# A change to a kernel

A Trainium2 kernel in Tile for eight cores. Each change is traced through the code before it is run; then its result is given, and at the end why.

## The inputs

From the reference program:

~~~python
D_MODEL = 1024
BATCH = 1
SEQ = 256
DEPTH = 1
ATTN_HEADS = 8
ATTN_WIDTH = D_MODEL // 2
ATTN_HEAD_DIM = ATTN_WIDTH // ATTN_HEADS
MLSTM_HEADS = 4
MLSTM_WIDTH = D_MODEL - ATTN_WIDTH
MLSTM_HEAD_DIM = MLSTM_WIDTH // MLSTM_HEADS
IN_COLS = 3 * ATTN_WIDTH + 2 * MLSTM_WIDTH
CONV_WIDTH = 4
MLSTM_CHUNK = 64
MOBA_BLOCK = 256
MOBA_TOPK = 3
MOBA_QCHUNK = 32
D_FF = ((8 * D_MODEL // 3 + 127) // 128) * 128
N_MOD = 9
EPS = 1e-6
kernel_name = 'hymba_moba_mlstm_macaron_adaln'
_first_inputs = setup_float32
_narrow_inputs = setup_float32
~~~

The reference program's inputs, by name, type and shape, before any split over the cores:

~~~text
x: bfloat16 [1, 256, 1024]
c: bfloat16 [1, 1024]
w_ada: bfloat16 [1, 1024, 9216]
b_ada: bfloat16 [1, 9216]
ffn1_norm: bfloat16 [1, 1024]
ffn1_w_gate: bfloat16 [1, 1024, 2816]
ffn1_w_up: bfloat16 [1, 1024, 2816]
ffn1_w_down: bfloat16 [1, 2816, 1024]
mix_norm: bfloat16 [1, 1024]
w_in: bfloat16 [1, 1024, 2560]
conv_w: bfloat16 [1, 4, 512]
conv_b: bfloat16 [1, 512]
w_q_m: bfloat16 [1, 4, 128, 128]
w_k_m: bfloat16 [1, 4, 128, 128]
w_v_m: bfloat16 [1, 4, 128, 128]
w_if: bfloat16 [1, 1536, 8]
b_if: bfloat16 [1, 8]
mlstm_norm: bfloat16 [1, 512]
mlstm_skip: bfloat16 [1, 512]
attn_norm: bfloat16 [1, 512]
w_out: bfloat16 [1, 1024, 1024]
ffn2_norm: bfloat16 [1, 1024]
ffn2_w_gate: bfloat16 [1, 1024, 2816]
ffn2_w_up: bfloat16 [1, 1024, 2816]
ffn2_w_down: bfloat16 [1, 2816, 1024]
final_norm: bfloat16 [1024]
~~~

## The kernel

This version passes the check below.

~~~python
import math
from concourse import bass, mybir
BF = mybir.dt.bfloat16
FH = mybir.dt.float16
F32 = mybir.dt.float32
I32 = mybir.dt.int32
AF = mybir.ActivationFunctionType
ALU = mybir.AluOpType
AX = mybir.AxisListType
ET = mybir.EngineType
ALL = ("core_a", "core_b", "hbm")
HEAD = ("core_a", "core_b")
EPS = 1e-6
PIECES = ((0, 4), (4, 6), (6, 8))
FFN_IN = ((0, 2), (2, 4), (4, 8))
MIX_IN = ((0, 2), (2, 6), (6, 8))
def input_shard_spec():
    return {
        "x": (None, ALL, None),
        "c": (None, ALL),
        "w_ada": (None, ALL, None),
        "ffn1_w_gate": (None, None, ALL),
        "ffn1_w_up": (None, None, ALL),
        "ffn1_w_down": (None, ALL, None),
        "ffn2_w_gate": (None, None, ALL),
        "ffn2_w_up": (None, None, ALL),
        "ffn2_w_down": (None, ALL, None),
        "conv_w": (None, None, HEAD),
        "conv_b": (None, HEAD),
        "w_q_m": (None, HEAD, None, None),
        "w_k_m": (None, HEAD, None, None),
        "w_v_m": (None, HEAD, None, None),
        "w_if": (None, HEAD, None),
        "mlstm_norm": (None, HEAD),
        "mlstm_skip": (None, HEAD),
    }
def kernel(tc, ins, outs):
    nc = tc.nc
    G = [list(range(8))]
    V, S, PE, GP, SP = nc.vector, nc.scalar, nc.tensor, nc.gpsimd, nc.sync
    def after(dma, ev):
        tc.add_manual_dep(dma.ins, ev.ins.name, mybir.DependencyInfo(mybir.DependencyClass.Sync, mybir.DependencyReason.DATA), reason="load order")
    with (
        tc.sbuf_pool(name="sb", bufs=1) as sb,
        tc.psum_pool(name="pa", bufs=8) as pa,
    ):
        def ps(name):
            return pa.tile([128, 512], F32, name=name, tag="a")
        def pst(name, dt=BF):
            return pa.tile([128, 1024], dt, name=name, tag="a")
        def T(name, shape, dt=F32):
            return sb.tile(list(shape), dt, name=name)
        ag1 = T("ag1", [128, 8, 16])
        ag2 = T("ag2", [128, 8, 8])
        ag3 = T("ag3", [128, 8, 16])
        ag4 = T("ag4", [128, 8, 24])
        ag5 = T("ag5", [128, 8, 8])
        h1a = [T(f"h1{a}", [128, 8, 32 * (b - a)], FH) for a, b in FFN_IN]
        r1 = [T(f"r1{i}", [128, 8, 32 * (b - a)], BF) for i, (a, b) in enumerate(PIECES)]
        h2a = [T(f"h2{a}", [128, 8, 32 * (b - a)], FH) for a, b in MIX_IN]
        gr = T("gr", [128, 8, 4])
        mixar = T("mixar", [128, 4, 32], BF)
        mixmr = T("mixmr", [128, 8, 32], BF)
        h3a = [T(f"h3{a}", [128, 8, 32 * (b - a)], BF) for a, b in FFN_IN]
        r2 = [T(f"r2{i}", [128, 8, 32 * (b - a)], BF) for i, (a, b) in enumerate(PIECES)]
        yall = [T(f"yall{h}", [32, 8, 256], BF) for h in "abcd"]
        shared = [ag1, ag2, ag3, ag4, ag5, *h1a, *r1, *h2a, gr, mixar, mixmr, *h3a, *r2, *yall]
        ct = T("ct", [128, 1], BF)
        ada = T("ada", [128, 9216], BF)
        rows = T("rows", [80, 128], BF)
        wg1, wu1, wg2, wu2 = (T(n, [128, 8, 352], BF) for n in ("wg1", "wu1", "wg2", "wu2"))
        wd1, wd2 = (T(n, [128, 3, 1024], BF) for n in ("wd1", "wd2"))
        win = T("win", [128, 8, 448], BF)
        woa = T("woa", [128, 4, 1024], BF)
        wom = T("wom", [128, 4, 1024], BF)
        xown = T("xown", [32, 1024], BF)
        wqkv = T("wqkv", [128, 3, 128], BF)
        rows2 = T("rows2", [31, 128], BF)
        an = T("an", [128, 4], BF)
        wif = T("wif", [128, 3, 8], BF)
        bif = T("bif", [1, 8], BF)
        with (
            tc.collective(replica_groups=G, shared_outs=[t[:] for t in shared], sems=len(shared)) as cc,
            tc.manual_schedule(engines={ET.PE, ET.Activation, ET.DVE, ET.Pool, ET.SP}),
        ):
            sems = dict(zip([id(t) for t in shared], cc.sems))
            def exchange(dst, src, repeat=None, rearrange=None, sizes=None):
                kw = dict(repeat=repeat) if repeat else dict(rearrange=rearrange)
                s = sems[id(dst)]
                n = cc.remote_dma_broadcast_einops(dst[:], src, remote_sem=s, sizes=sizes, **kw)
                cc.wait_inc(s, n, acquire=[dst[:]])
            def allgather(dst, src):
                exchange(dst, src, repeat="R p f -> S p R f")
            def alltoall(dst, src):
                exchange(dst, src, rearrange="R p S f -> S p R f")
            wa = ins["w_ada"][0]
            def ld(dst, src, ev=None, eng=SP):
                d = eng.dma_start(out=dst, in_=src)
                if ev is not None:
                    after(d, ev)
                return d
            def kp(src):
                return src.rearrange("(k p) f -> p k f", p=128)
            def ld_ada(c0, c1, ev=None):
                ld(ada[:, c0 * 128:c1 * 128], wa[:, c0 * 128:c1 * 128], ev)
            def ld_down(dst, src, ev=None):
                ld(dst[:, 0:2, :], kp(src[0][0:256, :]), ev)
                ld(dst[0:96, 2, :], src[0][256:352, :], ev)
            S.preload_act_table_set("natural_log_exp_and_others")
            ld_ada(0, 16)
            ld(ct[:], ins["c"][0].rearrange("(p o) -> p o", o=1), eng=S)
            ld(xown[:], ins["x"][0])
            ld(rows[0:72, :], ins["b_ada"][0].rearrange("(r f) -> r f", f=128), eng=S)
            ld(rows[72:80, :], ins["ffn1_norm"][0].rearrange("(r f) -> r f", f=128), eng=S)
            wgs, wus = kp(ins["ffn1_w_gate"][0]), kp(ins["ffn1_w_up"][0])
            ld(wg1[:, 0:4], wgs[:, 0:4])
            ld(wif[:], ins["w_if"][0].rearrange("(w p) g -> p w g", p=128))
            ld(wu1[:, 0:2], wus[:, 0:2])
            ident = T("ident", [128, 128], BF)
            identh = T("identh", [128, 128], FH)
            identf = T("identf", [128, 128])
            onesb = T("onesb", [128, 128], BF)
            onesf = T("onesf", [128, 256])
            tri = T("tri", [128, 256])
            ntri = T("ntri", [128, 256])
            mask = T("mask", [128, 256], BF)
            maskT = T("maskT", [128, 384], BF)
            xm = T("xm", [128, 260], FH)
            nonesb = T("nonesb", [1, 128], BF)
            trib = T("trib", [128, 256], BF)
            ntrib = T("ntrib", [128, 256], BF)
            vm = T("vm", [128, 2, 129], BF)
            zrow = T("zrow", [1, 256])
            epst = T("epst", [128, 1])
            lneps = T("lneps", [128, 1])
            dummy = T("dummy", [128, 256], BF)
            V.memset(dummy[:], 0.0)
            GP.memset(ident[:], 0.0)
            GP.affine_select(ident[:], ident[:], pattern=[[1, 128]], compare_op=ALU.not_equal, fill=1.0, base=0, channel_multiplier=-1)
            V.memset(epst[:], EPS)
            V.memset(lneps[:], math.log(EPS))
            V.memset(onesb[:], 1.0)
            V.memset(onesf[:], 1.0)
            V.memset(mask[:], 0.0)
            V.memset(maskT[:], 0.0)
            V.memset(xm[:, 0:4], 0.0)
            V.memset(vm[:, :, 128:129], 1.0)
            V.memset(zrow[:], 0.0)
            V.memset(nonesb[:], -1.0)
            V.memset(ntri[:], -1.0)
            GP.affine_select(tri[:], onesf[:], pattern=[[1, 256]], compare_op=ALU.is_ge, fill=0.0, base=0, channel_multiplier=-1)
            GP.affine_select(ntri[:], ntri[:], pattern=[[1, 256]], compare_op=ALU.is_ge, fill=0.0, base=0, channel_multiplier=-1)
            GP.affine_select(mask[:, 128:256], mask[:, 128:256], pattern=[[-1, 128]], compare_op=ALU.is_ge, fill=1e30, base=0, channel_multiplier=1)
            GP.affine_select(maskT[:, 0:128], maskT[:, 0:128], pattern=[[1, 128]], compare_op=ALU.is_ge, fill=-1e30, base=0, channel_multiplier=-1)
            GP.affine_select(maskT[:, 256:384], maskT[:, 256:384], pattern=[[1, 128]], compare_op=ALU.is_ge, fill=-1e30, base=0, channel_multiplier=-1)
            V.tensor_copy(identh[:], ident[:])
            V.tensor_copy(identf[:], ident[:])
            V.tensor_copy(trib[:], tri[:])
            V.tensor_copy(ntrib[:], ntri[:])
            def warm(n):
                p = ps("warm")
                for _ in range(n):
                    PE.matmul(p[:, 0:256], lhsT=dummy[:, 0:128], rhs=dummy[:], start=True, stop=True)
            def rsqrt(nm, src, scale, shape):
                x, y = T(nm + "x", shape), T(nm + "y", shape)
                S.activation(x[:], src, AF.Ln, scale=scale, bias=epst[0:shape[0], :])
                S.activation(y[:], x[:], AF.Exp, scale=-0.5)
                return y
            mods = T("mods", [128, 72])
            cons = T("cons", [128, 80])
            def ada_mm(c0, c1, nm, copy):
                p = ps(nm + "p")
                n = c1 - c0
                for j in range(n):
                    PE.matmul(p[:, j:j + 1], lhsT=ada[:, (c0 + j) * 128:(c0 + j + 1) * 128], rhs=ct[:], start=True, stop=True)
                snd = T(nm + "s", [128, n])
                return copy(snd[:], p[:, 0:n]), snd
            def ada_piece(c0, c1, dst, nm, copy):
                e, snd = ada_mm(c0, c1, nm, copy)
                allgather(dst, snd[:])
                return e
            def ada_red(c0, c1, src, nm):
                t = T(nm + "t", [128, c1 - c0])
                V.tensor_reduce(t[:], src[:].rearrange("p r c -> p c r"), axis=AX.X, op=ALU.add)
                return t
            def ada_add(c0, c1, t):
                V.tensor_tensor(mods[:, c0:c1], t[:], cons[:, c0:c1], ALU.add)
            def ada_sum(c0, c1, src, nm):
                ada_add(c0, c1, ada_red(c0, c1, src, nm))
            def norm_scale(nm, sc_col, norm):
                t = T(nm, [128, 8])
                V.scalar_tensor_tensor(t[:], in0=mods[:, sc_col:sc_col + 8], scalar=1.0, in1=norm, op0=ALU.add, op1=ALU.mult)
                return t
            ss = T("ss", [32, 2])
            junk = T("junk", [32, 1024], BF)
            warm(12)
            S.activation(junk[:, 0:384], xown[:, 0:384], AF.Square, accum_out=ss[:, 0:1])
            V.scalar_tensor_tensor(junk[:, 384:1024], in0=xown[:, 384:1024], scalar=1.0, in1=xown[:, 384:1024], op0=ALU.mult, op1=ALU.mult, accum_out=ss[:, 1:2])
            ev1, ad1s = ada_mm(0, 16, "ad1", S.copy)
            allgather(ag1, ad1s[:])
            ld(wg1[:, 4:8], wgs[:, 4:8], ev1)
            for j, n in enumerate(("w_q_m", "w_k_m", "w_v_m")):
                ld(wqkv[:, j, :], ins[n][0, 0])
            V.tensor_tensor(ss[:, 0:1], ss[:, 0:1], ss[:, 1:2], ALU.add)
            rst = rsqrt("n1", ss[:, 0:1], 1.0 / 1024, [32, 1])
            warm(4)
            tpc = pst("consT")
            PE.transpose(tpc[:, 0:80], rows[:], ident[0:80, 0:80])
            V.tensor_copy(cons[:], tpc[:, 0:80])
            dg1 = T("dg1", [32, 32], FH)
            V.tensor_scalar(dg1[:], identh[0:32, 0:32], rst[:, 0:1], None, op0=ALU.mult)
            warm(4)
            xT = [ps("xTa"), ps("xTb")]
            for k in range(8):
                PE.matmul(xT[k % 2][:, k * 32:(k + 1) * 32], lhsT=xown[:, k * 128:(k + 1) * 128], rhs=dg1[:], start=True, stop=True)
            warm(7)
            ada_sum(0, 16, ag1, "ad1")
            A1 = norm_scale("A1", 8, cons[:, 72:80])
            for q, (a, b) in enumerate(FFN_IN):
                o = T(f"n1h{q}", [128, 32 * (b - a)], FH)
                for k in range(a, b):
                    src = xT[k % 2][:, k * 32:(k + 1) * 32]
                    dst = o[:, (k - a) * 32:(k - a) * 32 + 32]
                    if k % 2 == 0:
                        V.tensor_scalar(dst, src, A1[:, k:k + 1], mods[:, k:k + 1], op0=ALU.mult, op1=ALU.add)
                    else:
                        evh = S.activation(dst, src, AF.Identity, scale=A1[:, k:k + 1], bias=mods[:, k:k + 1])
                allgather(h1a[q], o[:])
            S.preload_act_table_set("silu_and_others")
            ld(wu1[:, 2:4], wus[:, 2:4], evh)
            ld_ada(16, 24, evh)
            ld(wu1[:, 4:8], wus[:, 4:8], evh)
            ld_down(wd1, ins["ffn1_w_down"], evh)
            def chunk(t, pieces, k):
                for q, (a, b) in enumerate(pieces):
                    if a <= k < b:
                        return t[q][:, :, (k - a) * 32:(k - a) * 32 + 32]
            FT = ((0, 128), (128, 128), (256, 96))
            def ffn(nm, rhs, wg, wu, wd, gcol, recv, mid=None, post=None, halves=((0, 8),)):
                act = T(nm + "act", [128, 3, 256], BF)
                sg = T(nm + "sg", [128, 3, 256])
                hg = T(nm + "hg", [128, 8])
                def half_gate():
                    V.tensor_scalar(hg[:], mods[:, gcol:gcol + 8], 1.0, 0.5, op0=ALU.add, op1=ALU.mult)
                pg = [ps(nm + "pg") for _ in FT]
                for a, b in FFN_IN:
                    for i, (f0, fs) in enumerate(FT):
                        for k in range(a, b):
                            PE.matmul(pg[i][0:fs, 0:256], lhsT=wg[:, k, f0:f0 + fs], rhs=rhs(k), start=k == 0, stop=k == 7)
                        if b == 8:
                            S.activation(sg[0:fs, i, :], pg[i][0:fs, 0:256], AF.Silu)
                S.preload_act_table_set("natural_log_exp_and_others")
                pu = {}
                for a, b in halves:
                    for i, (f0, fs) in enumerate(FT):
                        if a == 0:
                            pu[i] = ps(nm + "pu")
                        for k in range(a, b):
                            PE.matmul(pu[i][0:fs, 0:256], lhsT=wu[:, k, f0:f0 + fs], rhs=rhs(k), start=k == 0, stop=k == 7)
                        if a == 0 and i == 1 and mid:
                            mid()
                        if b == 8:
                            V.tensor_tensor(act[0:fs, i, :], sg[0:fs, i, :], pu[i][0:fs, 0:256], ALU.mult)
                            post(i, half_gate)
                part = [T(f"{nm}part{i}", [128, 8, 32 * (b - a)], BF) for i, (a, b) in enumerate(PIECES)]
                pd = {}
                def down(d, i):
                    f0, fs = FT[i]
                    if d not in pd:
                        pd[d] = [ps(nm + "pd") for _ in range(2 if d == 7 else 1)]
                    n = 256 // len(pd[d])
                    for j, p in enumerate(pd[d]):
                        PE.matmul(p[:, 0:n], lhsT=wd[0:fs, i, d * 128:(d + 1) * 128], rhs=act[0:fs, i, j * n:(j + 1) * n], start=i == 0, stop=i == 2)
                for i in range(2):
                    for d in range(3):
                        down(d, i)
                for d in range(3):
                    down(d, 2)
                for q, (a, b) in enumerate(PIECES):
                    for d in range(a, b):
                        if d >= 3:
                            for i in range(3):
                                down(d, i)
                        m = 8 // len(pd[d])
                        for j, p in enumerate(pd[d]):
                            o = part[q][:, j * m:(j + 1) * m, (d - a) * 32:(d - a) * 32 + 32]
                            pv = p[:, 0:32 * m].rearrange("p (s t) -> p s t", t=32)
                            if (d + (j == 0 and m == 4)) % 2:
                                e = V.tensor_scalar(o, pv, hg[:, d:d + 1], None, op0=ALU.mult)
                            else:
                                S.activation(o, pv, AF.Copy, scale=hg[:, d:d + 1])
                    alltoall(recv[q], part[q][:])
                return e
            def recv_sum(p, recv):
                for r in range(8):
                    PE.matmul(p, lhsT=ident[:], rhs=recv[:, r, :], start=False, stop=r == 7, skip_group_check=True)
            def b3(ap, n=4):
                return ap.unsqueeze(2).to_broadcast([128, n, 32])
            def r3(t, n=4):
                return t[:].unsqueeze(1).to_broadcast([128, n, 32])
            def k3(ap):
                return ap.rearrange("p (k t) -> p k t", t=32)
            class Norm:
                def __init__(self, nm):
                    self.nm = nm
                    self.sq = T(nm + "sq", [128, 256], BF)
                    self.u = T(nm + "u", [128, 256])
                    self.p = ps(nm + "ss")
                def square(self, src, a, b):
                    S.activation(self.sq[:, a * 32:b * 32], src, AF.Square)
                def sum(self, a, b):
                    for k in range(a, b):
                        PE.matmul(self.p[:, 0:32], lhsT=onesb[:], rhs=self.sq[:, k * 32:(k + 1) * 32], start=k == 0, stop=k == 7)
                def scale(self, src, A, a, b):
                    V.tensor_tensor(k3(self.u[:, a * 32:b * 32]), k3(src), b3(A[:, a:b], b - a), ALU.mult)
                def finish(self):
                    self.r = rsqrt(self.nm, self.p[:, 0:32], 1.0 / 1024, [128, 32])
            def norm_send(n, dst, pieces, dt, sh=None):
                n.finish()
                S.preload_act_table_set("silu_and_others")
                o = [T(f"{n.nm}h{q}", [128, 32 * (b - a)], dt) for q, (a, b) in enumerate(pieces)]
                def mul(q, out):
                    a, b = pieces[q]
                    return V.tensor_tensor(k3(out), k3(n.u[:, a * 32:b * 32]), r3(n.r, b - a), ALU.mult)
                def add(q):
                    a, b = pieces[q]
                    return V.tensor_tensor(k3(o[q][:]), k3(n.u[:, a * 32:b * 32]), b3(mods[:, sh + a:sh + b], b - a), ALU.add)
                if sh is None:
                    for q in range(3):
                        e = mul(q, o[q][:])
                        allgather(dst[q], o[q][:])
                else:
                    for q in range(2):
                        mul(q, n.u[:, pieces[q][0] * 32:pieces[q][1] * 32])
                    for q in range(2):
                        add(q)
                        allgather(dst[q], o[q][:])
                    mul(2, n.u[:, pieces[2][0] * 32:pieces[2][1] * 32])
                    e = add(2)
                    allgather(dst[2], o[2][:])
                return e
            vec = T("vec", [128, 31])
            diag = T("diag", [128, 4, 128], BF)
            wT = T("wT", [128, 3, 128], BF)
            wif16 = T("wif16", [128, 3, 16], BF)
            b16 = T("b16", [1, 16], BF)
            wgate = T("wgate", [128, 32], BF)
            bgate = T("bgate", [128, 16])
            w16 = wif16[:].rearrange("p w (h d g) -> p w h d g", h=4, d=2)
            wv8 = wif[:].rearrange("p w (g h) -> p w h g", g=2)
            bi16 = b16[:].rearrange("p (h d g) -> p h d g", h=4, d=2)
            bi8 = bif[:].rearrange("p (g h) -> p h g", g=2)
            pid = SP.partition_id()
            wi = kp(ins["w_in"][0])
            def ld_win(c0, n, off, ev=None):
                ld(win[:, :, c0:c0 + n], wi[:, :, bass.ds(off, n)], ev)
            ld(bif[:], ins["b_if"][0:1, :], evh, eng=GP)
            ld(rows2[0:4, :], ins["conv_w"][0], eng=GP)
            ld(rows2[4:5, :], ins["conv_b"][0:1, :], eng=GP)
            ld(rows2[5:6, :], ins["mlstm_skip"][0:1, :], eng=GP)
            ld(rows2[6:7, :], ins["mlstm_norm"][0:1, :], eng=GP)
            for i, n in enumerate(("mix_norm", "ffn2_norm")):
                ld(rows2[7 + 8 * i:15 + 8 * i, :], ins[n][0].rearrange("(r f) -> r f", f=128), eng=GP)
            ld(rows2[23:31, :], ins["final_norm"].rearrange("(r f) -> r f", f=128), eng=GP)
            ld(an[:], ins["attn_norm"][0].rearrange("(q c) -> q c", c=4), eng=GP)
            def f1_mid():
                ev = ada_piece(16, 24, ag2, "ad2", V.tensor_copy)
                ld_ada(24, 40, ev)
                ld_win(0, 128, 1536 + (pid // 2) * 128)
            red2 = []
            def f1_post(i, half_gate):
                if i == 1:
                    red2.append(ada_red(16, 24, ag2, "ad2"))
                if i == 2:
                    ada_add(16, 24, red2[0])
                    half_gate()
            def f2_post(i, half_gate):
                if i == 0:
                    ada_sum(64, 72, ag5, "ad5")
                    half_gate()
            ev2 = ffn("f1", lambda k: chunk(h1a, FFN_IN, k), wg1, wu1, wd1, 16, r1, mid=f1_mid, post=f1_post, halves=((0, 4), (4, 8)))
            ld_win(320, 128, 2048 + (pid // 2) * 128, ev2)
            ld_win(128, 64, pid * 64)
            ada_piece(24, 40, ag3, "ad3", V.tensor_copy)
            tp, tp2 = pst("prep"), pst("prep2")
            PE.transpose(tp2[:, 0:31], rows2[:], ident[0:31, 0:31])
            V.tensor_copy(vec[:], tp2[:, 0:31])
            for d in range(2):
                for w in range(3):
                    V.tensor_copy(w16[:, w, :, d, :], wv8[:, w])
                V.tensor_scalar(bi16[:, :, d, :], bi8, 0.25, None, op0=ALU.mult)
            ada_sum(24, 40, ag3, "ad3")
            A2 = norm_scale("A2", 32, vec[:, 7:15])
            sh2, bsh = T("sh2", [128, 8], FH), T("bsh", [128, 3])
            V.tensor_copy(sh2[:], mods[:, 24:32])
            x1 = T("x1", [128, 256])
            x1p = [ps(f"f1pr{q}")[:, 0:32 * (b - a)] for q, (a, b) in enumerate(PIECES)]
            n2 = Norm("n2")
            for q, (a, b) in enumerate(PIECES):
                for k in range(a, b):
                    PE.matmul(x1p[q][:, (k - a) * 32:(k - a) * 32 + 32], lhsT=xown[:, k * 128:(k + 1) * 128], rhs=ident[0:32, 0:32], start=k == a, stop=False, skip_group_check=True)
            for q, (a, b) in enumerate(PIECES):
                recv_sum(x1p[q], r1[q])
                n2.square(x1p[q], a, b)
                n2.scale(x1p[q], A2, a, b)
            n2.sum(*PIECES[0])
            n2.sum(*PIECES[1])
            for j in range(3):
                PE.transpose(tp[:, j * 128:(j + 1) * 128], wqkv[:, j, :], ident[:])
            n2.sum(*PIECES[2])
            ev3 = norm_send(n2, h2a, MIX_IN, FH)
            ld_win(192, 64, 1024 + pid * 64, ev3)
            ld_win(256, 64, 512 + pid * 64)
            woas = ins["w_out"][0][0:512, :].rearrange("(q c) f -> q c f", c=4)
            ld(woa[:, 0:2], woas[:, 0:2])
            pw = ps("pwc")
            def shift_bias(j, c0):
                for k in range(8):
                    PE.matmul(pw[:, 48 + j:49 + j], lhsT=win[:, k, c0:c0 + 128], rhs=sh2[:, k:k + 1], start=k == 0, stop=k == 7)
            PE.matmul(pw[:, 32:48], lhsT=onesb[0:1, :], rhs=b16[:], start=True, stop=True)
            shift_bias(0, 0)
            warm(14)
            S.copy(bsh[:, 0:1], pw[:, 48:49])
            S.copy(bgate[:], pw[:, 32:48])
            S.copy(wT[:].rearrange("p a b -> p (a b)"), tp[:, 0:384])
            for q, (a, b) in enumerate(PIECES):
                S.copy(x1[:, a * 32:b * 32], x1p[q])
            for j in range(4):
                V.tensor_scalar(diag[:, j, :], ident[:], vec[:, j:j + 1], None, op0=ALU.mult)
            def proj(p, c0, n, ks=range(8)):
                for k in ks:
                    PE.matmul(p[0:n, 0:256], lhsT=win[:, k, c0:c0 + n], rhs=chunk(h2a, MIX_IN, k), start=k == 0, stop=k == 7)
            p_x, p_z, p_c, p_g, p_qv = (ps(n) for n in ("p_x", "p_z", "p_c", "p_g", "p_qv"))
            proj(p_x, 0, 128, range(0, 2))
            proj(p_z, 320, 128, range(0, 2))
            shift_bias(2, 320)
            proj(p_x, 0, 128, range(2, 8))
            S.copy(bsh[:, 2:3], pw[:, 50:51])
            V.tensor_scalar(xm[:, 4:260], p_x[:, 0:256], bsh[:, 0:1], None, op0=ALU.add)
            proj(p_z, 320, 128, range(2, 8))
            PE.matmul(pw[:, 0:16], lhsT=wT[:, 0, :], rhs=wif16[:, 0, :], start=True, stop=False)
            PE.matmul(pw[:, 0:16], lhsT=wT[:, 1, :], rhs=wif16[:, 1, :], start=False, stop=True)
            PE.matmul(pw[:, 16:32], lhsT=wT[:, 2, :], rhs=wif16[:, 2, :], start=True, stop=True)
            S.copy(wgate[:], pw[:, 0:32])
            for j in range(4):
                PE.matmul(p_c[:, 0:256], lhsT=diag[:, j, :], rhs=xm[:, 1 + j:257 + j], start=j == 0, stop=j == 3)
            xc, zs = T("xc", [128, 256], BF), T("zs", [128, 256])
            S.activation(zs[:], p_z[:, 0:256], AF.Silu, bias=bsh[:, 2:3])
            S.activation(xc[:], p_c[:, 0:256], AF.Silu, bias=vec[:, 4:5])
            S.preload_act_table_set("natural_log_exp_and_others")
            for t in range(2):
                PE.matmul(p_g[:, t * 16:(t + 1) * 16], lhsT=xm[:, 4 + t * 128:132 + t * 128], rhs=wgate[:, 16:32], start=t == 0, stop=False, skip_group_check=True)
            shift_bias(1, 128)
            proj(p_qv, 128, 128, range(0, 4))
            for t in range(2):
                PE.matmul(p_g[:, t * 16:(t + 1) * 16], lhsT=xc[:, t * 128:(t + 1) * 128], rhs=wgate[:, 0:16], start=False, stop=t == 1, skip_group_check=True)
            gs = T("gs", [128, 8, 4])
            ev4 = V.tensor_tensor(gs[:].rearrange("p s (t g) -> p t s g", t=2), p_g[:, 0:32].rearrange("p (t s g) -> p t s g", t=2, s=8), bgate[:].rearrange("p (s g) -> p s g", g=2).unsqueeze(1).to_broadcast([128, 2, 8, 2]), ALU.add)
            alltoall(gr, gs[:])
            ld_ada(40, 64, ev4)
            ld(woa[:, 2:4], woas[:, 2:4])
            ld(wom[:], kp(ins["w_out"][0][512:1024, :]), ev4)
            proj(p_qv, 128, 128, range(4, 8))
            qv = T("qv", [128, 256], BF)
            V.tensor_copy(bsh[:, 1:2], pw[:, 49:50])
            p_k, p_m, p_vm, p_W = ps("p_k"), ps("p_m"), ps("p_vm"), ps("p_W")
            kT = T("kT", [64, 256], BF)
            PE.matmul(p_m[:, 0:256], lhsT=wqkv[:, 0, :], rhs=xc[:], start=True, stop=True)
            PE.matmul(p_m[:, 256:512], lhsT=wqkv[:, 1, :], rhs=xc[:], start=True, stop=True)
            proj(p_k, 256, 64, range(0, 4))
            zn, zsn = T("zn", [128, 256], BF), T("zsn", [128, 256], BF)
            GP.tensor_scalar(zsn[:], zs[:], vec[:, 6:7], None, op0=ALU.mult)
            GP.tensor_scalar(zn[:], xc[:], vec[:, 5:6], None, op0=ALU.mult)
            GP.tensor_tensor(zn[:], zn[:], zs[:], ALU.mult)
            g4 = T("g4", [128, 2, 2])
            ab, el, acol = (T(n, [128, 2]) for n in ("ab", "el", "acol"))
            mnh, mnl, elh, ell, ih = (T(n, [128, 2], FH) for n in ("mnh", "mnl", "elh", "ell", "ih"))
            V.tensor_reduce(g4[:].rearrange("p a b -> p (a b)"), gr[:].rearrange("p (r d) f -> p d f r", d=2)[:, 0], axis=AX.X, op=ALU.add)
            fcol, icol = g4[:, :, 1], g4[:, :, 0]
            S.activation(ab[:], fcol, AF.Abs)
            S.activation(ab[:], ab[:], AF.Exp, scale=-1.0)
            S.activation(elh[:], ab[:], AF.Ln, bias=1.0)
            S.activation(el[:], ab[:], AF.Ln, bias=1.0)
            V.tensor_scalar(mnh[:], fcol, 0.0, None, op0=ALU.min)
            V.tensor_copy(ih[:], icol)
            V.tensor_scalar(qv[:], p_qv[:, 0:256], bsh[:, 1:2], None, op0=ALU.add)
            V.scalar_tensor_tensor(mnl[:], in0=fcol, scalar=0.0, in1=mnh[:], op0=ALU.min, op1=ALU.subtract)
            qm, km = T("qm", [128, 256], BF), T("km", [128, 256], BF)
            S.activation(km[:], p_m[:, 256:512], AF.Copy, scale=128.0 ** -0.5)
            S.copy(qm[:], p_m[:, 0:256])
            tz = pst("zsT")
            zsT = T("zsT", [128, 2, 128], BF)
            p_r, p_F = ps("p_r"), ps("p_F")
            p_s = [ps("p_s0"), ps("p_s1")]
            def row(lhsT, rhs, start, stop):
                PE.matmul(p_r[0:1, 0:256], lhsT=lhsT[:, 0:1], rhs=rhs[:, 0:256], start=start, stop=False, skip_group_check=True)
                PE.matmul(p_r[0:1, 128:256], lhsT=lhsT[:, 1:2], rhs=rhs[:, 0:128], start=False, stop=stop, skip_group_check=True)
            def col(m, rhs, start, stop):
                PE.matmul(p_F[:, 0:2], lhsT=m[:, 0:128], rhs=rhs[:], start=start, stop=False, skip_group_check=True)
                PE.matmul(p_F[:, 1:2], lhsT=m[:, 128:256], rhs=rhs[:, 0:1], start=False, stop=stop, skip_group_check=True)
            def score(t):
                n = 128 * (t + 1)
                PE.matmul(p_s[t][:, 0:n], lhsT=ident[:], rhs=mask[:, 256 - n:256], start=True, stop=False)
                PE.matmul(p_s[t][:, 0:n], lhsT=qv[0:64, t * 128:(t + 1) * 128], rhs=kT[:, 0:n], start=False, stop=True)
            mx, rsum = T("mx", [128, 2]), T("rsum", [128, 2])
            prob = T("prob", [128, 2, 256], BF)
            def row_max(t):
                V.tensor_reduce(mx[:, t:t + 1], p_s[t][:, 0:128 * (t + 1)], axis=AX.X, op=ALU.min)
            def softmax_exp(t):
                n = 128 * (t + 1)
                S.activation(prob[:, t, 0:n], p_s[t][:, 0:n], AF.Exp, scale=-1.0, bias=mx[:, t:t + 1], accum_out=rsum[:, t:t + 1])
            dgr = T("dgr", [128, 2, 128], FH)
            row(mnh, ntrib, True, False)
            for t in range(2):
                PE.matmul(p_r[0:1, t * 128:t * 128 + 128], lhsT=ih[:, t:t + 1], rhs=ident[:], start=False, stop=False, skip_group_check=True)
            proj(p_k, 256, 64, range(4, 6))
            row(elh, trib, False, True)
            proj(p_k, 256, 64, range(6, 8))
            for t in range(2):
                PE.matmul(p_vm[:, t * 128:(t + 1) * 128], lhsT=xm[:, 4 + t * 128:132 + t * 128], rhs=wqkv[:, 2, :], start=True, stop=True)
            PE.matmul(p_W[:, 0:384], lhsT=ident[:], rhs=maskT[:], start=True, stop=False, skip_group_check=True)
            V.tensor_tensor(ell[:], el[:], elh[:], ALU.subtract)
            V.tensor_scalar(kT[:], p_k[0:64, 0:256], -0.125, None, op0=ALU.mult)
            col(trib, mnh, True, False)
            col(trib, mnl, False, False)
            col(ntrib, elh, False, False)
            col(ntrib, ell, False, True)
            score(0)
            mrow = T("mrow", [1, 256], BF)
            V.tensor_tensor_scan(mrow[:], p_r[0:1, 0:256], zrow[:], 0.0, ALU.max, ALU.max)
            V.tensor_tensor(acol[:], icol, p_F[:, 0:2], ALU.subtract)
            row_max(0)
            V.tensor_copy(vm[:, :, 0:128], p_vm[:, 0:256].rearrange("p (a b) -> p a b", a=2))
            tv = pst("vT")
            p_ms = ps("p_ms")
            PE.matmul(p_W[:, 0:256], lhsT=nonesb[:], rhs=mrow[:], start=False, stop=False, skip_group_check=True)
            PE.matmul(p_W[:, 256:384], lhsT=nonesb[:], rhs=mrow[:, 128:256], start=False, stop=True, skip_group_check=True)
            PE.matmul(p_ms[:, 0:256], lhsT=km[:, 0:128], rhs=qm[:], start=True, stop=True)
            PE.matmul(p_ms[:, 256:384], lhsT=km[:, 128:256], rhs=qm[:, 128:256], start=True, stop=True)
            score(1)
            for t in range(2):
                PE.matmul(p_F[:, t:t + 1], lhsT=mrow[:, t * 128:t * 128 + 128], rhs=onesb[0:1, 0:1], start=False, stop=True, skip_group_check=True)
            for t in range(2):
                PE.transpose(tv[:, t * 64:(t + 1) * 64], qv[64:128, t * 128:(t + 1) * 128], ident[64:128, 64:128])
            for t in range(2):
                PE.transpose(tz[:, t * 128:(t + 1) * 128], zsn[:, t * 128:(t + 1) * 128], ident[:])
            v = T("v", [128, 2, 64], BF)
            W, em2 = T("W", [128, 384]), T("em2", [128, 2])
            S.activation(W[:, 0:256], p_W[:, 0:256], AF.Exp, bias=acol[:, 0:1])
            S.activation(W[:, 256:384], p_W[:, 256:384], AF.Exp, bias=acol[:, 1:2])
            softmax_exp(0)
            sT = T("sT", [128, 384], BF)
            V.tensor_tensor(sT[:, 0:256], p_ms[:, 0:256], W[:, 0:256], ALU.mult)
            V.tensor_tensor(sT[:, 256:384], p_ms[:, 256:384], W[:, 256:384], ALU.mult)
            row_max(1)
            softmax_exp(1)
            S.activation(em2[:], p_F[:, 0:2], AF.Exp, scale=-2.0, bias=lneps[:])
            V.tensor_copy(zsT[:].rearrange("p a b -> p (a b)"), tz[:, 0:256])
            V.reciprocal(rsum[:, 0:1], rsum[:, 0:1])
            GP.tensor_scalar(dgr[:, 0, :], identh[:], rsum[:, 0:1], None, op0=ALU.mult)
            p_n = [ps("p_n0"), ps("p_n1")]
            PE.matmul(p_n[0][:, 0:129], lhsT=sT[:, 0:128], rhs=vm[:, 0, :], start=True, stop=True)
            PE.matmul(p_n[1][:, 0:129], lhsT=sT[:, 128:256], rhs=vm[:, 0, :], start=True, stop=False)
            PE.matmul(p_n[1][:, 0:129], lhsT=sT[:, 256:384], rhs=vm[:, 1, :], start=False, stop=True)
            p_ad = ps("ad4p")
            st6, mv, d2, dsq = T("st6", [128, 2, 6]), T("mv", [128, 2, 2]), T("d2", [128, 2]), T("dsq", [128, 2])
            def ad4(a, b):
                for j in range(a, b):
                    PE.matmul(p_ad[:, j:j + 1], lhsT=ada[:, (40 + j) * 128:(41 + j) * 128], rhs=ct[:], start=True, stop=True)
            ad4(0, 20)
            V.bn_stats(st6[:, 0, :], p_n[0][:, 0:128])
            V.tensor_copy(v[:].rearrange("p a b -> p (a b)"), tv[:, 0:128])
            V.reciprocal(rsum[:, 1:2], rsum[:, 1:2])
            V.bn_stats(st6[:, 1, :], p_n[1][:, 0:128])
            V.tensor_scalar(dgr[:, 1, :], identh[:], rsum[:, 1:2], None, op0=ALU.mult)
            tpp = ps("probT")
            PE.matmul(tpp[:, 0:128], lhsT=prob[:, 0, 0:128], rhs=dgr[:, 0, :], start=True, stop=True)
            PE.matmul(tpp[:, 128:256], lhsT=prob[:, 1, 0:128], rhs=dgr[:, 1, :], start=True, stop=True)
            PE.matmul(tpp[:, 256:384], lhsT=prob[:, 1, 128:256], rhs=dgr[:, 1, :], start=True, stop=True)
            ad4(20, 24)
            for t in range(2):
                S.activation(dsq[:, t:t + 1], p_n[t][:, 128:129], AF.Square, scale=EPS ** 0.5)
            for t in range(2):
                V.bn_aggr(mv[:, t, :], st6[:, t, :])
            for t in range(2):
                V.scalar_tensor_tensor(d2[:, t:t + 1], in0=dsq[:, t:t + 1], scalar=em2[:, t:t + 1], in1=mv[:, t, 1:2], op0=ALU.max, op1=ALU.add)
            prT = T("prT", [128, 384], BF)
            S.copy(prT[:], tpp[:, 0:384])
            lnl, rl = T("lnl", [128, 2]), T("rl", [128, 2])
            S.activation(lnl[:], d2[:], AF.Ln)
            S.activation(rl[:], lnl[:], AF.Exp, scale=-0.5)
            ad4s = T("ad4s", [128, 24])
            S.copy(ad4s[:], p_ad[:, 0:24])
            allgather(ag4, ad4s[:])
            nz = T("nz", [128, 2, 128])
            for t in range(2):
                V.scalar_tensor_tensor(nz[:, t, :], in0=p_n[t][:, 0:128], scalar=mv[:, t, 0:1], in1=zsT[:, t, :], op0=ALU.subtract, op1=ALU.mult)
            p_o = ps("p_o")
            PE.matmul(p_o[0:64, 0:256], lhsT=v[:, 0, :], rhs=prT[:, 0:256], start=True, stop=False)
            PE.matmul(p_o[0:64, 128:256], lhsT=v[:, 1, :], rhs=prT[:, 256:384], start=False, stop=True)
            hn = T("hn", [128, 2, 128], BF)
            mixa, mixm = T("mixa", [64, 256], BF), T("mixm", [128, 256], BF)
            S.copy(mixa[:], p_o[0:64, 0:256])
            exchange(mixar, mixa[:].rearrange("p (s t) -> p s t", s=8), rearrange="R (p c) S f -> S (R p) c f", sizes=dict(c=4))
            tpn = [ps("hnT0"), ps("hnT1")]
            for t in range(2):
                PE.matmul(tpn[t][:, 0:128], lhsT=ident[:], rhs=zn[:, t * 128:t * 128 + 128], start=True, stop=False)
            for t in range(2):
                V.tensor_scalar(hn[:, t, :], nz[:, t, :], rl[:, t:t + 1], None, op0=ALU.mult)
            for t in range(2):
                PE.matmul(tpn[t][:, 0:128], lhsT=hn[:, t, :], rhs=ident[:], start=False, stop=True)
            V.tensor_copy(mixm[:, 0:128], tpn[0][:, 0:128])
            ev5 = S.copy(mixm[:, 128:256], tpn[1][:, 0:128])
            alltoall(mixmr, mixm[:].rearrange("p (s t) -> p s t", s=8))
            ld_ada(64, 72, ev5)
            ld(wg2[:], kp(ins["ffn2_w_gate"][0]), ev5)
            ld(wu2[:], kp(ins["ffn2_w_up"][0]), ev5)
            oan = T("oan", [128, 4, 32], BF)
            sqa = T("sqa", [128, 128], BF)
            V.tensor_tensor(oan[:], mixar[:], an[:].unsqueeze(2).to_broadcast([128, 4, 32]), ALU.mult)
            S.activation(k3(sqa[:]), mixar[:], AF.Square)
            ada_sum(40, 64, ag4, "ad4")
            g2p = T("g2p", [128, 8])
            V.tensor_scalar(g2p[:], mods[:, 40:48], 1.0, None, op0=ALU.add)
            A3 = norm_scale("A3", 56, vec[:, 15:23])
            p_a = ps("p_a")
            p_wa = [ps("p_wa0"), ps("p_wa1")]
            p_wm = [ps("p_wm0"), ps("p_wm1")]
            pre, x2 = T("pre", [128, 256]), T("x2", [128, 256])
            sl = [slice(0, 128), slice(128, 256)]
            def w_att(h):
                for d in range(4 * h, 4 * h + 4):
                    o = (d % 4) * 32
                    for c in range(4):
                        PE.matmul(p_wa[h][:, o:o + 32], lhsT=woa[:, c, d * 128:(d + 1) * 128], rhs=oan[:, c, :], start=c == 0, stop=c == 3)
            def w_mem(h):
                for d in range(4 * h, 4 * h + 4):
                    o = (d % 4) * 32
                    for r in range(4):
                        PE.matmul(p_wm[h][:, o:o + 32], lhsT=wom[:, r, d * 128:(d + 1) * 128], rhs=mixmr[:, 2 * r, :], start=r == 0, stop=r == 3)
            for c in range(4):
                PE.matmul(p_a[:, 0:32], lhsT=onesb[:], rhs=sqa[:, c * 32:(c + 1) * 32], start=c == 0, stop=c == 3)
            w_att(0)
            w_att(1)
            ra = rsqrt("na", p_a[:, 0:32], 1.0 / 512, [128, 32])
            for h in range(2):
                V.tensor_tensor(k3(pre[:, sl[h]]), k3(p_wa[h][:, 0:128]), r3(ra), ALU.mult)
            w_mem(0)
            w_mem(1)
            n3 = Norm("n3")
            y0, y1 = T("y0", [128, 128]), T("y1", [128, 128])
            for d in range(4):
                S.activation(y0[:, d * 32:d * 32 + 32], p_wm[0][:, d * 32:d * 32 + 32], AF.Copy, scale=g2p[:, d:d + 1])
            _, ad5s = ada_mm(64, 72, "ad5", S.copy)
            for h in range(2):
                V.tensor_tensor(k3(pre[:, sl[h]]), k3(pre[:, sl[h]]), b3(g2p[:, h * 4:h * 4 + 4]), ALU.mult)
            V.tensor_tensor(pre[:], pre[:], x1[:], ALU.add)
            V.tensor_tensor(x2[:, sl[0]], pre[:, sl[0]], y0[:], ALU.add)
            n3.square(x2[:, sl[0]], 0, 4)
            V.tensor_tensor(k3(y1[:]), k3(p_wm[1][:, 0:128]), b3(g2p[:, 4:8]), ALU.mult)
            n3.scale(x2[:, sl[0]], A3, 0, 4)
            V.tensor_tensor(x2[:, sl[1]], pre[:, sl[1]], y1[:], ALU.add)
            n3.square(x2[:, sl[1]], 4, 8)
            n3.scale(x2[:, sl[1]], A3, 4, 8)
            n3.sum(0, 4)
            warm(2)
            n3.sum(4, 8)
            ev7 = norm_send(n3, h3a, FFN_IN, BF, 48)
            allgather(ag5, ad5s[:])
            warm(12)
            ld_down(wd2, ins["ffn2_w_down"], ev7)
            ffn("f2", lambda k: chunk(h3a, FFN_IN, k), wg2, wu2, wd2, 64, r2, post=f2_post)
            sq = T("sq", [128, 256], BF)
            u = T("u", [128, 256], BF)
            p_t = ps("p_t")
            tp = [pst("yTa"), pst("yTb")]
            def fin_sum(a, b):
                for k in range(a, b):
                    PE.matmul(p_t[0:32, 0:1], lhsT=sq[:, k * 32:(k + 1) * 32], rhs=onesb[:, 0:1], start=k == 0, stop=k == 7)
            def fin_tr(a, b):
                for k in range(a, b):
                    PE.transpose(tp[k // 4][0:32, (k % 4) * 128:(k % 4) * 128 + 128], u[:, k * 32:(k + 1) * 32], ident[:])
            pf = [ps(f"f2p{q}") for q in range(len(PIECES))]
            for q, (a, b) in enumerate(PIECES):
                PE.matmul(pf[q][:, 0:32 * (b - a)], lhsT=identf[:], rhs=x2[:, a * 32:b * 32], start=True, stop=False, skip_group_check=True)
            for q, (a, b) in enumerate(PIECES):
                w = 32 * (b - a)
                sl = slice(a * 32, b * 32)
                p = pf[q]
                recv_sum(p[:, 0:w], r2[q])
                S.activation(sq[:, sl], p[:, 0:w], AF.Square)
                V.tensor_tensor(k3(u[:, sl]), k3(p[:, 0:w]), b3(vec[:, 23 + a:23 + b], b - a), ALU.mult)
            fin_sum(*PIECES[0])
            fin_sum(*PIECES[1])
            fin_tr(*PIECES[0])
            fin_sum(*PIECES[-1])
            fin_tr(*PIECES[1])
            fin_tr(*PIECES[2])
            rf = rsqrt("nf", p_t[0:32, 0:1], 1.0 / 1024, [32, 1])
            yt = [T(f"yt{h}", [32, 256], BF) for h in range(4)]
            for h in (0, 2, 1, 3):
                src = tp[h // 2][0:32, (h % 2) * 256:(h % 2) * 256 + 256]
                if h < 2:
                    V.tensor_scalar(yt[h][:], src, rf[:, 0:1], None, op0=ALU.mult)
                else:
                    S.activation(yt[h][:], src, AF.Copy, scale=rf[:, 0:1])
                allgather(yall[h], yt[h][:])
            for h in (0, 2, 1, 3):
                SP.dma_start(out=outs[0][0][:, h * 256:(h + 1) * 256].rearrange("(r p) f -> p r f", p=32), in_=yall[h][:])
~~~

## The check

Each version is built for the chip and then run in the instruction-level simulator with its race detector on. The run must end, and the outputs must be finite and agree with the reference within bounds. A version can fail by a data race, a semaphore race, a deadlock, NaN or inf, wrong values, a read of memory that it has not written, or a refusal by the build. The simulator fills memory that was never written with NaN and refuses most reads of bytes that still belong to an earlier tile. Tile gives a tile its slot at its first write; tiles of one tag take their slots in the order in which the code first writes them, while other ready work may be reordered; a deadlock over slots is found when the kernel is built.

## Change 1, to the kernel above

~~~diff
--- before.py
+++ after.py
@@ -412,7 +412,7 @@
             ld_win(192, 64, 1024 + pid * 64, ev3)
             ld_win(256, 64, 512 + pid * 64)
             woas = ins["w_out"][0][0:512, :].rearrange("(q c) f -> q c f", c=4)
-            ld(woa[:, 0:2], woas[:, 0:2])
+            ld(woa[:, 0:3], woas[:, 0:3])
             pw = ps("pwc")
             def shift_bias(j, c0):
                 for k in range(8):
@@ -458,7 +458,7 @@
             ev4 = V.tensor_tensor(gs[:].rearrange("p s (t g) -> p t s g", t=2), p_g[:, 0:32].rearrange("p (t s g) -> p t s g", t=2, s=8), bgate[:].rearrange("p (s g) -> p s g", g=2).unsqueeze(1).to_broadcast([128, 2, 8, 2]), ALU.add)
             alltoall(gr, gs[:])
             ld_ada(40, 64, ev4)
-            ld(woa[:, 2:4], woas[:, 2:4])
+            ld(woa[:, 3:4], woas[:, 3:4])
             ld(wom[:], kp(ins["w_out"][0][512:1024, :]), ev4)
             proj(p_qv, 128, 128, range(4, 8))
             qv = T("qv", [128, 256], BF)
@@ -510,34 +510,33 @@
                 n = 128 * (t + 1)
                 S.activation(prob[:, t, 0:n], p_s[t][:, 0:n], AF.Exp, scale=-1.0, bias=mx[:, t:t + 1], accum_out=rsum[:, t:t + 1])
             dgr = T("dgr", [128, 2, 128], FH)
+            for t in range(2):
+                PE.matmul(p_vm[:, t * 128:(t + 1) * 128], lhsT=xm[:, 4 + t * 128:132 + t * 128], rhs=wqkv[:, 2, :], start=True, stop=True)
             row(mnh, ntrib, True, False)
             for t in range(2):
                 PE.matmul(p_r[0:1, t * 128:t * 128 + 128], lhsT=ih[:, t:t + 1], rhs=ident[:], start=False, stop=False, skip_group_check=True)
-            proj(p_k, 256, 64, range(4, 6))
+            PE.matmul(p_W[:, 0:384], lhsT=ident[:], rhs=maskT[:], start=True, stop=False, skip_group_check=True)
             row(elh, trib, False, True)
-            proj(p_k, 256, 64, range(6, 8))
-            for t in range(2):
-                PE.matmul(p_vm[:, t * 128:(t + 1) * 128], lhsT=xm[:, 4 + t * 128:132 + t * 128], rhs=wqkv[:, 2, :], start=True, stop=True)
-            PE.matmul(p_W[:, 0:384], lhsT=ident[:], rhs=maskT[:], start=True, stop=False, skip_group_check=True)
             V.tensor_tensor(ell[:], el[:], elh[:], ALU.subtract)
-            V.tensor_scalar(kT[:], p_k[0:64, 0:256], -0.125, None, op0=ALU.mult)
             col(trib, mnh, True, False)
             col(trib, mnl, False, False)
             col(ntrib, elh, False, False)
             col(ntrib, ell, False, True)
-            score(0)
+            proj(p_k, 256, 64, range(4, 8))
+            S.activation(kT[:], p_k[0:64, 0:256], AF.Copy, scale=-0.125)
+            p_ms = ps("p_ms")
+            PE.matmul(p_ms[:, 0:256], lhsT=km[:, 0:128], rhs=qm[:], start=True, stop=True)
+            PE.matmul(p_ms[:, 256:384], lhsT=km[:, 128:256], rhs=qm[:, 128:256], start=True, stop=True)
             mrow = T("mrow", [1, 256], BF)
             V.tensor_tensor_scan(mrow[:], p_r[0:1, 0:256], zrow[:], 0.0, ALU.max, ALU.max)
             V.tensor_tensor(acol[:], icol, p_F[:, 0:2], ALU.subtract)
-            row_max(0)
             V.tensor_copy(vm[:, :, 0:128], p_vm[:, 0:256].rearrange("p (a b) -> p a b", a=2))
             tv = pst("vT")
-            p_ms = ps("p_ms")
             PE.matmul(p_W[:, 0:256], lhsT=nonesb[:], rhs=mrow[:], start=False, stop=False, skip_group_check=True)
             PE.matmul(p_W[:, 256:384], lhsT=nonesb[:], rhs=mrow[:, 128:256], start=False, stop=True, skip_group_check=True)
-            PE.matmul(p_ms[:, 0:256], lhsT=km[:, 0:128], rhs=qm[:], start=True, stop=True)
-            PE.matmul(p_ms[:, 256:384], lhsT=km[:, 128:256], rhs=qm[:, 128:256], start=True, stop=True)
+            score(0)
             score(1)
+            row_max(0)
             for t in range(2):
                 PE.matmul(p_F[:, t:t + 1], lhsT=mrow[:, t * 128:t * 128 + 128], rhs=onesb[0:1, 0:1], start=False, stop=True, skip_group_check=True)
             for t in range(2):
~~~

### Trace

1. The diff, in order.
- Hunk 1: the early `woa` load covers c 0 to 2 instead of c 0 to 1 (SBUF, SP queue).
- Hunk 2: the later `woa` load covers c 3 only.
- Hunk 3, PE: the two `p_vm` matmuls move ahead of `row(mnh, ...)`; the `p_W` mask matmul moves between the `ih` matmuls and `row(elh, ...)`; `proj(p_k)` for k 4 to 7 becomes one call after the four `col` calls; the `p_ms` pair moves ahead of the mrow matmuls; `score(0)` moves behind them.
- Hunk 3, other engines: `kT` is now written by ScalarE instead of VectorE; `row_max(0)` moves behind the `vm` copy and is written after `score(1)`. Tag "a" first writes change order.

2. `woa` coverage. `woas` is [128, 4, 1024]. The first load fills `woa[:, 0:3]`, the second `woa[:, 3:4]`: 3 + 1 = 4, disjoint, with equal shapes on both sides. `w_att` reads c = 0..3 much later, and Tile orders each read after its load. The union of written bytes is as before.

3. Is the ScalarE write of `kT` legal and equal? `S.activation(kT[:], p_k[0:64, 0:256], AF.Copy, scale=-0.125)` reads fp32 PSUM and writes bf16 SBUF, [64,256] on both sides. The Trainium skill says ScalarE may read PSUM, that an ACTIVATE computes func(scale·in + bias), and that copy is filler in every table set. The factor is the same power of two, so the values agree. The only readers are the two `score` calls, both after the write in code, so the dependency is tracked.

4. Accumulation groups.
- `p_k`: `proj(p_k, 256, 64, range(0, 4))` starts at k = 0; the new call runs k = 4, 5, 6, 7 and stops at 7. All eight terms appear once, and the bank is its own.
- `p_W`: start with `maskT`, then the two mrow matmuls with start=False; the start still precedes them.
- `p_r`: `row(mnh)` starts, `ih` adds, `row(elh)` stops. The `p_W` start falls in between; could it clear `p_r` bits? It clears only its own bank, and two live tiles never share a bank.
- `p_vm`, `p_ms`: complete start/stop matmuls on disjoint columns; nothing accumulates afterwards.

5. Slots of tag "a". First writes from `pw` on: pw 0, warm 1, p_x 2, p_z 3, p_c 4, p_g 5, p_qv 6, p_m 7, p_k 8, p_vm 9, p_r 10, p_W 11, p_F 12, p_ms 13, p_s0 14, p_s1 15, tv 16, tz 17, p_n0 18, p_n1 19, p_ad 20, tpp 21. Even under the strict case, each taking the slot of the tile eight back:
- p_k needs pw, freed by the `bsh[:, 1:2]` copy; p_vm needs the warm tile, long done.
- p_r, p_W and p_F need p_x, p_z and p_c, read for `xm`, `zs` and `xc`.
- p_ms needs p_g, read for `gs`; p_s0 needs p_qv, read for `qv`.
- p_s1 needs p_m, read for `km` and `qm`.
- tv needs p_k, freed by `kT`; tz needs p_vm, freed by the `vm` copy.
- p_n0 needs p_r (scan); p_n1 needs p_W (`W` exps); p_ad needs p_F (`em2`); tpp needs p_ms (`sT`).
Every releasing reader is written before the claimant and depends only on earlier work.

6. Can the in-order queues form a cycle? PE: p_vm, row, ih, p_W, row, col, p_k, p_ms, mrow matmuls, score(0), score(1). VectorE: `ell`, scan, `acol`, `vm` copy, `row_max(0)`. ScalarE: `km`, `qm`, `kT`, then the `W` exps. PE's p_ms waits on `km`/`qm`; the mrow matmuls wait on the scan, which needs only `p_r`. `score(0)` waits on `kT`, which needs p_k, already issued. `row_max(0)` waits for score(0), and nothing between the scan and score(1) waits for `row_max(0)`. `sT` follows it on VectorE, after the `W` exps, which need `acol`. All edges point backwards in code.

7. Moved reads. `p_vm` uses `xm` and `wqkv[:, 2, :]`, both written earlier. `p_ms` is named before its matmuls. `ell` is written before `col(ntrib, ell, ...)`. The mrow additions to `p_F` stay after `acol` reads it, and that write-after-read is tracked. `softmax_exp(0)` comes after `row_max(0)` in code.

8. Bank conflicts: ScalarE reads p_k after its stop, while PE goes on in p_ms; VectorE reads p_s0 while PE may write p_s1. Distinct live tiles hold distinct banks, and same-bank pairs get dependencies.

9. Weighing: no fault found. The riskiest new access is `score(0)` reading `kT` from another engine behind the reordered slots; the `S.activation(kT[:], ...)` placed before it closes that. The forecast is a pass.

Verdict before the run: it passes the check (chance of passing: 93 in 100).

### Result

The version passed the check.

## Why change 1 passed

A near version read memory that it had not written, or went out of bounds:

~~~text
concourse.bass_interp.WorkerFailure: Worker process crashed during simulation: 2 (exit code 1), 3 (exit code 1), 4 (exit code 1), 5 (exit code 1), 6 (exit code 1), 7 (exit code 1)
Worker 2 raised RuntimeError: Attempt to read data for psum tensor p_s0_742 (id: 46) accessed memory that's potentially conflicting with
- p_qv_631 (line 48, id: 38)
(The other workers' errors are in this exception's `raised`, and on stderr.)
~~~

From that version to this one:

~~~diff
--- before.py
+++ after.py
@@ -532,5 +532,4 @@
             V.tensor_tensor(acol[:], icol, p_F[:, 0:2], ALU.subtract)
             V.tensor_copy(vm[:, :, 0:128], p_vm[:, 0:256].rearrange("p (a b) -> p a b", a=2))
-            row_max(0)
             tv = pst("vT")
             PE.matmul(p_W[:, 0:256], lhsT=nonesb[:], rhs=mrow[:], start=False, stop=False, skip_group_check=True)
@@ -538,4 +537,5 @@
             score(0)
             score(1)
+            row_max(0)
             for t in range(2):
                 PE.matmul(p_F[:, t:t + 1], lhsT=mrow[:, t * 128:t * 128 + 128], rhs=onesb[0:1, 0:1], start=False, stop=True, skip_group_check=True)
~~~

The fragile place is the position of `row_max(0)` relative to `score(0)`. `row_max(0)` reads `p_s[0][:, 0:128]`, and the only writers of that tile are the two matmuls in `score(0)`. Here `score(0)` and `score(1)` are written first and `row_max(0)` after them, so the reduce has a producer to wait for and a slot to read.

The near version differs only in that line: `row_max(0)` stood after the `vm` copy, before `score(0)`. The reduce then came before any write of its tile. The message reports a read of `p_s0_742` in memory "potentially conflicting with" `p_qv_631`. The two names share tag "a" with bufs=8, and counted in order of first write `p_qv` is eight before `p_s0`, so the bank likely still belonged to `p_qv`. The message names the tiles, not the instruction; that the reader was `row_max(0)` follows from the single moved line.

The deciding rule comes from the check's text and the message: a tile gets its slot at its first write, and most reads of bytes that still belong to an earlier tile, this reduce's among them, are refused.

The other moves hold: `kT` is written before both scores, the `p_k` group runs k 0 to 7 in its own bank, and `p_W` is started before the mrow matmuls.

On a chip. No chip run of this version is shown, and a pass in the simulator leaves that open.

The trace in hindsight. The forecast was right. Step 1 holds the deciding order: it says that `row_max(0)` "is written after `score(1)`", and so after `score(0)`. Step 7, which checks the moved reads, says only "`softmax_exp(0)` comes after `row_max(0)` in code", without checking that `score(0)` precedes `row_max(0)`. Step 6 adds that "`row_max(0)` waits for score(0)", which holds because of that line order; no step says what would follow if the reduce were written first. Step 5's count is right: `p_s0` is index 14 and `p_qv` index 6, eight apart, as the message's pair fits. Step 9 named `kT` as the riskiest access; the near version shows it was `p_s0`. The result settles, for the simulator, the slot and queue doubts of steps 5 and 6.

To carry over. When a reduce or other read of a rotating-tag PSUM tile moves together with the matmuls that fill it, check that the first write of that tile is still written before the read.
